# Start the second half of the first gate projection in the first k-group, keep its partial sums in the transposed-input buffer, and move the buffers and lane rates around it

A Trainium2 kernel in Tile, reviewed for correctness before it was run.

## The reference

~~~python
import math
import jax, jax.numpy as jnp
from jax import lax
import numpy as np
D_MODEL = 2048
BATCH = 1
SEQ = 256
DEPTH = 1
SSM_WIDTH = D_MODEL // 2
SSM_GROUP = 16
SSM_GROUPS = SSM_WIDTH // SSM_GROUP
SSM_STATE = 64
DT_MIN = 0.001
DT_MAX = 0.1
ATTN_HEADS = 8
HEAD_DIM = 128
ATTN_WIDTH = ATTN_HEADS * HEAD_DIM
MOBA_BLOCK = 256
MOBA_TOPK = 3
Q_BLOCK = 128
REL_BUCKETS = 32
REL_MAX_DIST = 128
D_FF = 4 * D_MODEL
N_MOD = 6
EPS = 1e-6
NEG_INF = -1e30
IN_WIDTH = SSM_WIDTH + 3 * ATTN_WIDTH + 2 * D_MODEL
kernel_name = "hybrid_s5_moba_gated_block"
def rms_norm(x, g):
    x32 = x.astype(jnp.float32)
    y = x32 * lax.rsqrt(jnp.mean(x32 * x32, axis=-1, keepdims=True) + EPS)
    return (y * g.astype(jnp.float32)).astype(x.dtype)
def _ssm_combine(lhs, rhs):
    a_re1, a_im1, b_re1, b_im1 = lhs
    a_re2, a_im2, b_re2, b_im2 = rhs
    a_re = a_re2 * a_re1 - a_im2 * a_im1
    a_im = a_re2 * a_im1 + a_im2 * a_re1
    b_re = a_re2 * b_re1 - a_im2 * b_im1 + b_re2
    b_im = a_re2 * b_im1 + a_im2 * b_re1 + b_im2
    return (a_re, a_im, b_re, b_im)
def s5_branch(u, a_re, a_im, log_dt, b_re, b_im, c_re, c_im, d_skip, w_glu, b_glu):
    bsz, seq_len, _ = u.shape
    f32 = jnp.float32
    u32 = u.astype(f32).reshape(bsz, seq_len, SSM_GROUPS, SSM_GROUP)
    a_re = a_re.astype(f32)
    a_im = a_im.astype(f32)
    dt = jnp.exp(log_dt.astype(f32))[:, None]
    mag = jnp.exp(dt * a_re)
    abar_re = mag * jnp.cos(dt * a_im)
    abar_im = mag * jnp.sin(dt * a_im)
    den = a_re * a_re + a_im * a_im
    p_re = abar_re - 1.0
    f_re = (p_re * a_re + abar_im * a_im) / den
    f_im = (abar_im * a_re - p_re * a_im) / den
    b_re = b_re.astype(f32)
    b_im = b_im.astype(f32)
    bbar_re = f_re[..., None] * b_re - f_im[..., None] * b_im
    bbar_im = f_re[..., None] * b_im + f_im[..., None] * b_re
    bu_re = jnp.einsum('blgp,gnp->blgn', u32, bbar_re)
    bu_im = jnp.einsum('blgp,gnp->blgn', u32, bbar_im)
    a_seq_re = jnp.broadcast_to(abar_re, bu_re.shape)
    a_seq_im = jnp.broadcast_to(abar_im, bu_im.shape)
    _, _, s_re, s_im = lax.associative_scan(
        _ssm_combine, (a_seq_re, a_seq_im, bu_re, bu_im), axis=1)
    y = (jnp.einsum('blgn,gpn->blgp', s_re, c_re.astype(f32))
         - jnp.einsum('blgn,gpn->blgp', s_im, c_im.astype(f32)))
    y = y.reshape(bsz, seq_len, SSM_WIDTH) + d_skip.astype(f32) * u32.reshape(bsz, seq_len, SSM_WIDTH)
    y = jax.nn.gelu(y).astype(u.dtype)
    return y * jax.nn.sigmoid(y @ w_glu + b_glu)
def t5_bucket(rel):
    n = jnp.maximum(rel, 0)
    max_exact = REL_BUCKETS // 2
    nf = jnp.maximum(n, 1).astype(jnp.float32)
    large = max_exact + (jnp.log(nf / max_exact) / math.log(REL_MAX_DIST / max_exact)
                         * (REL_BUCKETS - max_exact)).astype(jnp.int32)
    large = jnp.minimum(large, REL_BUCKETS - 1)
    return jnp.where(n < max_exact, n, large)
def moba_attention(q, k, v, rel_bias):
    bsz, seq_len = q.shape[0], q.shape[1]
    n_blk = -(-seq_len // MOBA_BLOCK)
    pad = n_blk * MOBA_BLOCK - seq_len
    n_sel = min(MOBA_TOPK, n_blk - 1)
    q = q.transpose(0, 2, 1, 3)
    k = jnp.pad(k.transpose(0, 2, 1, 3), ((0, 0), (0, 0), (0, pad), (0, 0)))
    v = jnp.pad(v.transpose(0, 2, 1, 3), ((0, 0), (0, 0), (0, pad), (0, 0)))
    kb = k.reshape(bsz, ATTN_HEADS, n_blk, MOBA_BLOCK, HEAD_DIM)
    vb = v.reshape(bsz, ATTN_HEADS, n_blk, MOBA_BLOCK, HEAD_DIM)
    kmean = jnp.mean(kb.astype(jnp.float32), axis=3).astype(k.dtype)
    bias_table = rel_bias.T
    head_ix = jnp.arange(ATTN_HEADS)
    n_qblk = seq_len // Q_BLOCK
    scale = HEAD_DIM ** -0.5
    blk_off = jnp.arange(MOBA_BLOCK)
    def one_block(i):
        b = i // n_qblk
        q0 = (i % n_qblk) * Q_BLOCK
        own = q0 // MOBA_BLOCK
        qc = lax.dynamic_slice_in_dim(lax.dynamic_index_in_dim(q, b, 0, keepdims=False),
                                      q0, Q_BLOCK, axis=1)
        kb_b = lax.dynamic_index_in_dim(kb, b, 0, keepdims=False)
        vb_b = lax.dynamic_index_in_dim(vb, b, 0, keepdims=False)
        q_pos = q0 + jnp.arange(Q_BLOCK)
        k_own = lax.dynamic_index_in_dim(kb_b, own, 1, keepdims=False)
        v_own = lax.dynamic_index_in_dim(vb_b, own, 1, keepdims=False)
        rel_own = q_pos[:, None] - (own * MOBA_BLOCK + blk_off)[None, :]
        s_own = (jnp.einsum('hqd,hsd->hqs', qc, k_own).astype(jnp.float32) * scale
                 + bias_table[:, t5_bucket(rel_own)].astype(jnp.float32))
        s_own = jnp.where(rel_own[None] >= 0, s_own, NEG_INF)
        if n_sel == 0:
            p = jax.nn.softmax(s_own, axis=-1).astype(v.dtype)
            return jnp.einsum('hqs,hsd->hqd', p, v_own)
        gate = jnp.einsum('hqd,hnd->hqn', qc, kmean[b]).astype(jnp.float32)
        gate = jnp.where(jnp.arange(n_blk) < own, gate, NEG_INF)
        _, sel = lax.top_k(gate, n_sel)
        valid = jnp.arange(n_sel) < own
        kg = kb_b[head_ix[:, None, None], sel]
        vg = vb_b[head_ix[:, None, None], sel]
        rel_sel = q_pos[None, :, None, None] - (sel[..., None] * MOBA_BLOCK + blk_off)
        s_sel = (jnp.einsum('hqd,hqksd->hqks', qc, kg).astype(jnp.float32) * scale
                 + bias_table[head_ix[:, None, None, None], t5_bucket(rel_sel)].astype(jnp.float32))
        s_sel = jnp.where(valid[None, None, :, None], s_sel, NEG_INF)
        s = jnp.concatenate([s_sel.reshape(ATTN_HEADS, Q_BLOCK, n_sel * MOBA_BLOCK), s_own], axis=-1)
        p = jax.nn.softmax(s, axis=-1).astype(v.dtype)
        p_sel = p[..., :n_sel * MOBA_BLOCK].reshape(ATTN_HEADS, Q_BLOCK, n_sel, MOBA_BLOCK)
        return (jnp.einsum('hqks,hqksd->hqd', p_sel, vg)
                + jnp.einsum('hqs,hsd->hqd', p[..., n_sel * MOBA_BLOCK:], v_own))
    o = lax.map(one_block, jnp.arange(bsz * n_qblk))
    o = o.reshape(bsz, n_qblk, ATTN_HEADS, Q_BLOCK, HEAD_DIM).transpose(0, 1, 3, 2, 4)
    return o.reshape(bsz, seq_len, ATTN_WIDTH)
def setup_inputs(seed: int = 0) -> dict:
    key = jax.random.key(seed)
    ks = jax.random.split(key, 24)
    f32 = jnp.float32
    nrm = lambda k, shape, s: jax.random.normal(k, shape, f32) * s
    n_idx = jnp.arange(SSM_STATE, dtype=f32)
    a_re = -0.5 + nrm(ks[4], (DEPTH, SSM_GROUPS, SSM_STATE), 0.01)
    a_im = math.pi * n_idx + nrm(ks[5], (DEPTH, SSM_GROUPS, SSM_STATE), 0.01)
    log_dt = jax.random.uniform(ks[6], (DEPTH, SSM_GROUPS), f32,
                                math.log(DT_MIN), math.log(DT_MAX))
    return {
        "x": nrm(ks[0], (BATCH, SEQ, D_MODEL), 1.0),
        "c": nrm(ks[1], (BATCH, D_MODEL), 1.0),
        "rel_bias": nrm(ks[2], (REL_BUCKETS, ATTN_HEADS), 0.5),
        "w_ada": nrm(ks[3], (DEPTH, D_MODEL, N_MOD * D_MODEL), 0.5 * D_MODEL ** -0.5),
        "b_ada": nrm(ks[7], (DEPTH, N_MOD * D_MODEL), 0.02),
        "norm_mix_g": 1.0 + nrm(ks[8], (DEPTH, D_MODEL), 0.02),
        "w_in": nrm(ks[9], (DEPTH, D_MODEL, IN_WIDTH), D_MODEL ** -0.5),
        "ssm_a_re": a_re,
        "ssm_a_im": a_im,
        "ssm_log_dt": log_dt,
        "ssm_b_re": nrm(ks[10], (DEPTH, SSM_GROUPS, SSM_STATE, SSM_GROUP), (2 * SSM_GROUP) ** -0.5),
        "ssm_b_im": nrm(ks[11], (DEPTH, SSM_GROUPS, SSM_STATE, SSM_GROUP), (2 * SSM_GROUP) ** -0.5),
        "ssm_c_re": nrm(ks[12], (DEPTH, SSM_GROUPS, SSM_GROUP, SSM_STATE), (2 * SSM_STATE) ** -0.5),
        "ssm_c_im": nrm(ks[13], (DEPTH, SSM_GROUPS, SSM_GROUP, SSM_STATE), (2 * SSM_STATE) ** -0.5),
        "ssm_d": nrm(ks[14], (DEPTH, SSM_WIDTH), 1.0),
        "w_glu": nrm(ks[15], (DEPTH, SSM_WIDTH, SSM_WIDTH), SSM_WIDTH ** -0.5),
        "b_glu": nrm(ks[16], (DEPTH, SSM_WIDTH), 0.02),
        "w_proj_ssm": nrm(ks[17], (DEPTH, SSM_WIDTH, D_MODEL), SSM_WIDTH ** -0.5),
        "w_proj_attn": nrm(ks[18], (DEPTH, ATTN_WIDTH, D_MODEL), ATTN_WIDTH ** -0.5),
        "w_out": nrm(ks[19], (DEPTH, D_MODEL, D_MODEL), D_MODEL ** -0.5),
        "norm_mlp_g": 1.0 + nrm(ks[20], (DEPTH, D_MODEL), 0.02),
        "w_ff1": nrm(ks[21], (DEPTH, D_MODEL, D_FF), D_MODEL ** -0.5),
        "w_ff2": nrm(ks[22], (DEPTH, D_FF, D_MODEL), D_FF ** -0.5),
        "norm_final_g": 1.0 + nrm(ks[23], (D_MODEL,), 0.02),
    }
def reference(x, c, rel_bias, w_ada, b_ada, norm_mix_g, w_in, ssm_a_re, ssm_a_im, ssm_log_dt,
              ssm_b_re, ssm_b_im, ssm_c_re, ssm_c_im, ssm_d, w_glu, b_glu, w_proj_ssm,
              w_proj_attn, w_out, norm_mlp_g, w_ff1, w_ff2, norm_final_g):
    bsz, seq_len, _ = x.shape
    split_at = [SSM_WIDTH, SSM_WIDTH + ATTN_WIDTH, SSM_WIDTH + 2 * ATTN_WIDTH,
                SSM_WIDTH + 3 * ATTN_WIDTH, SSM_WIDTH + 3 * ATTN_WIDTH + D_MODEL]
    c_act = jax.nn.silu(c)
    for l in range(DEPTH):
        mod = c_act @ w_ada[l] + b_ada[l]
        sh1, sc1, g1, sh2, sc2, g2 = [m[:, None, :] for m in jnp.split(mod, N_MOD, axis=-1)]
        h = rms_norm(x, norm_mix_g[l]) * (1.0 + sc1) + sh1
        proj = h @ w_in[l]
        u, q, k, v, ga, gb = jnp.split(proj, split_at, axis=-1)
        y_ssm = s5_branch(u, ssm_a_re[l], ssm_a_im[l], ssm_log_dt[l], ssm_b_re[l], ssm_b_im[l],
                          ssm_c_re[l], ssm_c_im[l], ssm_d[l], w_glu[l], b_glu[l])
        shp = (bsz, seq_len, ATTN_HEADS, HEAD_DIM)
        y_att = moba_attention(q.reshape(shp), k.reshape(shp), v.reshape(shp), rel_bias)
        merged = (jax.nn.sigmoid(ga) * (y_ssm @ w_proj_ssm[l])
                  + jax.nn.sigmoid(gb) * (y_att @ w_proj_attn[l]))
        x = x + g1 * (merged @ w_out[l])
        h2 = rms_norm(x, norm_mlp_g[l]) * (1.0 + sc2) + sh2
        x = x + g2 * (jnp.square(jax.nn.relu(h2 @ w_ff1[l])) @ w_ff2[l])
    return rms_norm(x, norm_final_g)
_drawn_inputs = setup_inputs
def setup_inputs(seed=0):
    import zlib
    import numpy as np
    out = dict(_drawn_inputs(seed))
    spreads = {}
    factors = {'rel_bias': 3.412,
     'norm_mix_g': 8.0,
     'ssm_a_re': 64.0,
     'ssm_a_im': 64.0,
     'ssm_log_dt': 64.0,
     'ssm_b_re': 64.0,
     'ssm_b_im': 64.0,
     'ssm_c_re': 64.0,
     'ssm_c_im': 64.0,
     'w_glu': 2.732,
     'b_glu': 64.0,
     'norm_mlp_g': 6.184,
     'norm_final_g': 8.323}
    for name, (base, spread) in spreads.items():
        noise = np.random.default_rng([zlib.crc32(name.encode()), seed]).standard_normal(out[name].shape)
        drawn = base * np.exp(spread * noise) if base else spread * noise
        out[name] = __import__('jax').numpy.asarray(drawn.astype(out[name].dtype))
    for name, factor in factors.items():
        out[name] = (out[name] * factor).astype(out[name].dtype)
    return out
~~~

## The kernel before

This version passed the check below.

Parts that the change does not touch are left out, as marked.

~~~python
import math
from contextlib import ExitStack, nullcontext
import numpy as np
import concourse.bacc as bacc
import concourse.bass as bass
import concourse.tile as tile
from concourse import mybir
from concourse.bass_utils import run_bass_kernel_spmd as _run
from concourse.masks import make_identity
F32 = mybir.dt.float32
F32R = mybir.dt.float32r
I32 = mybir.dt.int32
AF = mybir.ActivationFunctionType
OP = mybir.AluOpType
AX = mybir.AxisListType
P = 128
S = 256
D = 2048
KT = D // P
DFF = 8192
H = 8
EPS = 1e-6
NEG = -1e30
MAGIC = 12582912.0
LOG2E = 1.4426950408889634
LN2H = 0.693145751953125
LN2L = math.log(2.0) - LN2H
INV2PI = 1.0 / (2.0 * math.pi)
PI1 = 6.28125
PI2 = float(np.float32(np.round((2 * math.pi - PI1) * 2.0 ** 20) / 2.0 ** 20))
PI3 = 2 * math.pi - PI1 - PI2
SIN2PI = 2.0 * math.pi * (1.0 - 2.0 ** -21)
GELU_A = math.sqrt(0.044715)
GELU_B = math.sqrt(2.0 / math.pi)
VL = 383
OFF = 300
HOT = 4000
OF1 = 3000
SR1 = .27
SR2 = 1.4
SC = 1.0
NS = 2
SL = 18
R1 = .92
R2 = .56
R3 = .0
R4 = .5
RS0 = .6
RS1 = .3
RS2 = .3
RS3 = .7
GR = (4, 6, 6)
RAT = 1.5
RSS = .43
RPA = .75
RWO = .6
RM = 1.05
NP = 4
TW = 3
TF = 3
def _bucket_onehot():
    d = np.arange(256)
    nf = np.maximum(d, 1).astype(np.float32)
    large = 16 + (np.log(nf / np.float32(16)) / np.float32(math.log(8.0)) * np.float32(16)).astype(np.int32)
    b = np.where(d < 16, d, np.minimum(large, 31))
    oh = np.zeros((32, VL), np.float32)
    oh[b, 255 - d] = 1.0
    return oh
class Kern:
    def __init__(self, ctx, tc, a, out):
        self.tc, self.nc, self.a, self.out = tc, tc.nc, a, out
        e = ctx.enter_context
        self.cp = e(tc.tile_pool(name="cp", bufs=1))
        self.big = e(tc.tile_pool(name="big", bufs=1))
        self.wp = e(tc.tile_pool(name="wp", bufs=3))
        self.ps = e(tc.tile_pool(name="ps", bufs=1, space=bass.MemoryType.PSUM))
        self.dr = e(tc.tile_pool(name="dr", bufs=1, space=bass.MemoryType.DRAM))
        self.lanes = {}
        self.early = True
        self.last = self.gate = self.hgate = self.agate = None
# ... lines 81 to 86 left out
    def bank(self, name):
        return self.ps.tile([P, 512], F32, name=name, tag="mm", bufs=5)
    def four(self, name):
        if self.turn is None:
            return [self.bank(f"{name}{b}") for b in range(4)]
        self.turn = not self.turn
        if self.turn:
            return [self.bank(f"{name}{b}") for b in range(4)]
        return [self.bank(f"{name}0")] + [self.aux(f"{name}{b}") for b in range(1, 4)]
    def aux(self, name):
        return self.ps.tile([P, 512], F32, name=name, tag="ax", bufs=3)
    def tmp(self, name):
        return self.bank(name) if self.early else self.aux(name)
    def slot(self, tag, shape, dt=F32, name=None):
        return self.big.tile(shape, dt, name=name or tag, tag=tag, bufs=1)
# ... lines 102 to 105 left out
    def idle(self, n):
        o = self.aux("unread")[:, 0:S]
        for _ in range(n):
            with self.after(self.adac):
                self.nc.tensor.matmul(o, self.whi[:, 0:P], self.whi[:, 0:S], start=True, stop=True)
    def lane(self, name, jobs, rate, credit=0.0):
        self.lanes[name] = [list(jobs), rate, credit]
    def pace(self, name, rate):
# ... lines 114 to 124 left out
    def load(self, src, kt, c0):
        w = self.wp.tile([P, 1024], F32, name="wraw", tag="wraw", bufs=7)
        if isinstance(kt, list):
            rows = src[kt[0] * P:(kt[0] + 2) * P, c0:c0 + 512].rearrange("(k p) c -> p k c", p=P)
            self.last = self.nc.sync.dma_start(w.rearrange("p (k c) -> p k c", k=2), rows)
        else:
            self.last = self.nc.sync.dma_start(w, src[kt * P:(kt + 1) * P, c0:c0 + 1024])
        return w
    def split(self, hi, lo, src):
        with self.after(self.hgate):
            h = self.nc.scalar.copy(hi, src)
        with self.after(self.gate):
            s = self.nc.vector.tensor_sub(lo, src, hi.bitcast(F32))
        self.done.append((s, h))
        return s
    def stream(self, src, kts, c0, homes=()):
        homes = list(homes)
        for kt in kts:
            with self.tc.high_priority(offset=OFF):
                w = self.load(src, kt, c0)
                if homes:
                    hi, lo = homes.pop(0)
                else:
                    hi = self.wp.tile([P, 1024], F32R, name="whi", tag="whi", bufs=4)
                    lo = self.wp.tile([P, 1024], F32R, name="wlo", tag="wlo", bufs=4)
                self.gate, self.hgate = self.gates.pop(0) if self.gates else (None, None)
                self.split(hi, lo, w)
                self.gate = self.hgate = None
            if not isinstance(kt, list):
                self.want(kt)
            yield kt, hi, lo
            self.step()
    def gemm_t(self, src, kts, c0, xh, xl, koff=0, mid={}, homes=()):
        nc = self.nc
        banks = self.four("pt")
        n = len(kts)
        for i, (kt, hi, lo) in enumerate(self.stream(src, kts, c0, homes)):
            kx = kt - koff
            if i in mid:
                mid[i]()
            for blk in range(8):
                o = banks[blk // 2][:, (blk % 2) * S:(blk % 2 + 1) * S]
# ... lines 167 to 171 left out
                if blk == 3:
                    self.mid = self.mm
            self.whi = hi
        return banks
    def gemm_d(self, src, kts, c0, x2):
        nc = self.nc
        banks = self.four("pd")
        pairs = self.pairs(list(kts))
        n = len(pairs)
        for i, (ks, hi, lo) in enumerate(self.stream(src, pairs, c0)):
            for blk in range(4):
                for k, kt in enumerate(ks):
# ... lines 184 to 188 left out
        return banks
    def gemm_n(self, src, kts, c0, xh, xl, koff=0, tail=1):
        nc = self.nc
        banks = self.four("pn")
        n = len(kts)
        held, prev = [], None
        for i, unit in enumerate(self.stream(src, kts, c0)):
            u = (i,) + unit
            held.append(u)
# ... lines 198 to 214 left out
    def ada_first(self, j, kt, done, home=None, gate=None):
# ... lines 216 to 218 left out
        def load(i):
            if home is None:
                w = st[i] = self.wp.tile([P, 1024], F32, name="wraw", tag="wraw", bufs=7)
            else:
                w = st[i] = home[i]
            with self.after(self.last):
                ld = nc.sync.dma_start(w, self.a["wan"][j, kt, i])
            if self.early or home is not None:
                self.last = ld
        def total(i):
# ... lines 229 to 237 left out
            if i == 1:
                acc = self.s4[:, 512 + P * n:640 + P * n]
                self.acopy = nc.scalar.copy(acc, p)
                st["acc"], st["last"] = acc, m
        def fold(gate=None):
# ... lines 243 to 247 left out
    def ada_job(self, vec, k0, n, done, ring=None):
        nc, v = self.nc, self.nc.vector
        pc = self.cp.tile([P, 2 * n], F32, name="pc", tag=f"pc{n}", bufs=3)
        st = {}
        def load(i):
            w = st[i] = ring.pop(0) if ring else self.wp.tile([P, 1024], F32, name="wraw", tag="wraw", bufs=7)
# ... lines 254 to 258 left out
        def total(i):
# ... lines 260 to 263 left out
            if i == 2 * n - 1:
                s = self.cp.tile([P, n], F32, name="pcs", tag=f"pcs{n}", bufs=2)
# ... lines 266 to 268 left out
    def shift_job(self, row, wb):
        nc, v = self.nc, self.nc.vector
        st = {}
        def load(i):
            w = st[i] = self.wp.tile([P, 1024], F32, name="wraw", tag="wraw", bufs=7)
# ... lines 274 to 283 left out
    def ada_wide(self, vec, k0, n, done, ring):
        nc, v = self.nc, self.nc.vector
        pc = self.cp.tile([P, n], F32, name="pw", tag=f"pw{n}", bufs=3)
# ... lines 287 to 308 left out
    def ringed(self, units, free):
# ... lines 310 to 327 left out
        return jobs
    def ada_bcast(self, cols, dst, gate=None):
        p = self.aux("adab")
        for i in range(4):
            with self.after(gate):
                self.nc.tensor.matmul(p[:, i * P:(i + 1) * P], cols[:, i:i + 1].to_broadcast([P, P]), self.ident,
                                      start=True, stop=True)
        self.nc.scalar.copy(dst, p)
    def col(self, name, n):
        return self.cp.tile([P, n], F32, name=name, tag=name)
# ... lines 338 to 366 left out
    def load_x(self):
        self.x = self.slot("X16", [P, 2, D], name="x")
        def piece(t, c):
            with self.after(None if self.early else self.last):
                self.nc.sync.dma_start(self.x[:, t, c], self.a["x"][0, t * P:(t + 1) * P, c])
        return [lambda t=t, c=c: piece(t, slice(c, c + 1024)) for c in (0, 1024) for t in range(2)]
    def rstd(self, ss, n, name):
        nc = self.nc
        v = self.cp.tile([P, n], F32, name=name + "v", tag=name + "v")
        s = self.cp.tile([P, n], F32, name=name + "s", tag=name + "s")
        t = self.cp.tile([P, n], F32, name=name + "t", tag=name + "t")
# ... lines 378 to 406 left out
    def make_h1(self, k0, A, B, n=2):
        nc = self.nc
        h = self.big.tile([P, 2, S], F32, name="htmp", tag="htmp", bufs=1)
# ... lines 410 to 414 left out
    def bias_prep(self):
# ... lines 416 to 418 left out
        vec = self.cp.tile([P, 3, H], F32, name="bvec", tag="bvec")
        rb = self.cp.tile([32, H], F32, name="rb", tag="rb")
# ... lines 421 to 428 left out
    def bias_write(self):
# ... lines 430 to 433 left out
        row = self.dr.tile([1, 3 * P * H], F32, name="scr1")
        nc.gpsimd.dma_start(row[0].rearrange("(c p h) -> p c h", p=P, h=H), vec)
        self.scr = self.dr.tile([32, 3 * P * H], F32, name="scr")
# ... lines 437 to 466 left out
    def ssm_params(self):
# ... lines 468 to 503 left out
        AB = self.col("AB", 128)
        A = AB.rearrange("p (c k j) -> p c k j", c=2, k=2)
# ... lines 506 to 575 left out
    def ssm_build1(self, part):
        c = self.cmp
        if part == 1:
            self.drain(5)
            self.bp = self.slot("VT", [P, 2, 32, 4, 16], name="bp")
        bp = self.bp if part else None
        A1, A2 = [(self.Are[:, k], self.Aim[:, k]) for k in range(2)]
        if part == 0:
            return self.cmul(c[:, 2], c[:, 3], self.fr, self.fi, c[:, 0], c[:, 1])
        elif part < 3:
            x = (c[:, 2], c[:, 3]) if part == 1 else (bp[:, 0, :, 3], bp[:, 1, :, 3])
            return self.cmul(bp[:, 0, :, 4 - part], bp[:, 1, :, 4 - part], *A1, *x)
        else:
            return self.cmul(bp[:, 0, :, 0:2], bp[:, 1, :, 0:2], *A2, bp[:, 0, :, 2:4], bp[:, 1, :, 2:4])
    def ssm_build2(self, i, b):
# ... lines 591 to 593 left out
        for k in range(8):
            for h in range(2):
                q = slice(64 * h, 64 * h + 64)
                nc.tensor.matmul(p[q, k * 64:(k + 1) * 64], self.VT[q, i, 8 * b + k, :], self.ident[q, q],
                                 start=True, stop=True)
        nc.scalar.copy(self.VT[:, i, 8 * b:8 * b + 8, :], p.rearrange("q (k n) -> q k n", n=64))
    def ssm_build3(self, part):
        c = self.cc
# ... lines 602 to 606 left out
    def ssm_build4(self):
# ... lines 608 to 613 left out
        def spread(b):
            nr = self.tt[:, b % 2].rearrange("p (i j s c) -> p i j s c", i=2, s=4, c=16)
            for i in range(2):
                nc.scalar.copy(nr[:, i], self.cmp[:, 2 + i, 8 * b:8 * b + 8, None, :].to_broadcast([P, 8, 4, 16]))
        def block(b):
            nr = self.tt[:, b % 2].rearrange("p (i j s c) -> p i j s c", i=2, s=4, c=16)
# ... lines 620 to 640 left out
    def ssm_builds(self):
        return ([self.bias_prep, self.ssm_load_bc] + [lambda: None] * 3 + [self.bias_write]
                + sum([self.parts(self.ssm_build1, i) for i in range(4)], []) + [self.ssm_cc]
                + sum([self.parts(self.ssm_build3, i) for i in (0, 1)], [])
                + [lambda i=i, b=b: self.ssm_build2(i, b) for i in range(2) for b in range(4)] + self.ssm_build4())
    def pairs(self, kts):
        return [kts[i:i + 2] for i in range(0, len(kts), 2)]
    def make_h(self, x, kts, A, B, gate=None, to=None):
        nc = self.nc
        self.h_lo = []
        ah, al = to or (self.ah, self.al)
        for ks in self.pairs(kts):
            p = self.tmp("trh")
# ... lines 654 to 658 left out
            h = self.big.tile([P, 2, S], F32, name="htmp", tag="htmp", bufs=1)
# ... lines 660 to 665 left out
            o = slice(ks[0], ks[-1] + 1)
            self.h_lo.append(self.split(ah[:, o, :], al[:, o, :], h[:, 0:len(ks), :]))
    def attn1(self, h):
        nc, v = self.nc, self.nc.vector
        s = self.asc[:, h % 2, 0:384]
        qT, kT = self.qk[:, 0, h, :], self.qk[:, 1, h, :]
        p = self.aux("sco")
# ... lines 673 to 677 left out
        st = self.cp.tile([P, 6], F32, name="ast", tag="ast", bufs=2)
# ... lines 679 to 685 left out
    def attn2(self, h):
        nc = self.nc
        s, pT = self.asc[:, h % 2, 0:384], self.asc[:, h % 2, 384:768]
        p2 = self.aux("ptr")
        for i in range(3):
            nc.tensor.transpose(p2[:, i * P:(i + 1) * P], s[:, i * P:(i + 1) * P], self.ident)
        nc.scalar.copy(pT, p2[:, 0:384])
    def attn3(self, h):
        nc = self.nc
        pT = self.asc[:, h % 2, 384:768]
        p3 = self.aux("pav")
        hs = slice(h * P, (h + 1) * P)
        nc.tensor.matmul(p3[:, 0:S], self.v[:, 0, hs], pT[:, 0:S], start=True, stop=True)
        nc.tensor.matmul(p3[:, P:S], self.v[:, 1, hs], pT[:, S:384], start=False, stop=True,
                         skip_group_check=True)
        nc.scalar.copy(self.yatt[:, h, :], p3[:, 0:S])
    def attn_jobs(self):
        def job(*fs):
# ... lines 704 to 720 left out
    def hop_in(self):
        self.U2 = self.slot("S4", [P, 4, 512], name="u2")
        self.hop(False, self.nc.gpsimd)
    def hop_out(self):
# ... lines 725 to 780 left out
    def ssm_ys(self, b):
        nc = self.nc
        p = self.aux("ys")
        for k in range(8):
            c = slice(k * 64, (k + 1) * 64)
            j = 4 * k + b
            for i in range(3):
                for h in range(2):
# ... lines 789 to 792 left out
                    else:
                        nc.tensor.matmul(p[q, c], self.RT[q, j, :], self.U2[q, b, c], start=False, stop=True)
        nc.scalar.copy(self.U2[:, b, :], p)
    def ssm_gelu(self):
        nc, v = self.nc, self.nc.vector
        for h in range(4):
            y = self.U2[:, h, :]
            t = self.big.tile([P, 512], F32, name="gt", tag="htmp", bufs=1)
# ... lines 801 to 806 left out
    def body(self):
        nc, a, v = self.nc, self.a, self.nc.vector
        with self.hot():
            self.s4 = self.slot("S4", [P, 2048], name="s4")
            self.tz0 = self.slot("T", [P, 2048], name="tz0")
            rc = self.tz0[:, 1408:1424]
# ... lines 813 to 817 left out
            nc.scalar.activation(self.col("dum0", 1), self.eps, AF.Silu)
            x = self.x = self.slot("X16", [P, KT, S], name="xt")
            for i in range(4):
                nc.sync.dma_start(x[:, 4 * i:4 * i + 4, :], a["xt"][:, 4 * i:4 * i + 4, :])
            self.cz = self.tz0[:, 1536:2048].rearrange("p (k m) -> p k m", k=KT)
            nc.gpsimd.memset(self.cz, 0.0)
            nc.scalar.activation(rc, rc, AF.Silu)
# ... lines 825 to 830 left out
        self.consts()
        A1, B1 = self.col("A1", KT), self.col("B1", KT)
        A2, B2 = self.col("A2", KT), self.col("B2", KT)
        def fin_scale(vec, A, g, k0, n):
            s = slice(k0, k0 + n)
# ... lines 836 to 854 left out
        def totals(parts):
# ... lines 856 to 858 left out
            for units, fold, last in parts:
                fold(parts[1][2]())
        win = a["w_in"][0]
        with self.tc.high_priority(offset=OF1):
            self.norm1()
            a2 = self.slot("A2", [P, 2, KT, S], F32R, name="ah")
            self.ah, self.al = a2[:, 0], a2[:, 1]
            parts0 = modn(0)
            for units, fold, last in parts0:
# ... lines 868 to 880 left out
        def follow(kt):
            def f():
                with self.tc.high_priority(offset=OF1):
                    parts = modn(kt, homes[kt], (self.mid, self.mm))
                    for units, fold, last in parts:
                        for ld, tot in units:
                            ld()
                    self.scale1(kt, n=1)
                    totals(parts)
                    self.idle(8)
                    self.make_h1(kt, A1, B1, 1)
                    self.gates = [(None, self.acopy)] + ([(None, self.done[-1][1])] * 3 if kt == 3 else [])
            return f
        self.early = False
        self.qk = self.slot("S1", [P, 2, 8, S], name="qk")
        self.v = self.slot("SV", [P, 2, 1024], name="v")
        self.uT = self.slot("S3", [P, 4, 8, 64], name="uT")
        def qk_evac(i, banks, add):
            for b in range(4):
                d = self.qk[:, i, 2 * b:2 * b + 2, :]
                src = banks[b].rearrange("p (k s) -> p k s", s=S)
                if add:
                    v.tensor_add(d, d, src)
                else:
                    nc.scalar.copy(d, src)
        def v_evac(banks, add):
            for b in range(4):
                d = self.v[:, b // 2, (b % 2) * 512:(b % 2 + 1) * 512]
                if add:
                    v.tensor_add(d, d, banks[b])
                else:
                    nc.scalar.copy(d, banks[b])
        def u_evac(banks, add):
            for b in range(4):
                d = self.uT[:, :, 2 * b:2 * b + 2, :]
                src = banks[b].rearrange("p (k c s) -> p s k c", k=2, s=4)
                if add:
                    v.tensor_add(d, d, src)
                else:
                    nc.scalar.copy(d, src)
        gpart = {}
        def g_evac(banks, add):
            if add:
                self.ga = self.slot("X16", [P, KT, S], name="ga")
            else:
                gpart["p"] = self.slot("S4", [P, 8, S], name="gp")
            for b in range(4):
                s = slice(2 * b, 2 * b + 2)
                src = banks[b].rearrange("p (k s) -> p k s", s=S)
                if add:
                    v.tensor_add(self.ga[:, s, :], gpart["p"][:, s, :], src)
                else:
                    nc.scalar.copy(gpart["p"][:, s, :], src)
        g1t = {}
        def gcol(vec, ch, acc):
            s = self.cp.tile([P, 4], F32, name="gc", tag=f"gc{ch}", bufs=1)
            v.tensor_add(s, acc, self.bada[vec][:, 4 * ch:4 * ch + 4])
            return s
        def fin_g1(ch):
            def f(acc):
                g1t[ch] = gcol(2, ch, acc)
            return f
        def g1_row(ch):
            while ch not in g1t:
                self.lanes["ada"][0].pop(0)()
            if ch == 0:
                g1t["t"] = self.slot("S4", [P, D], name="g1b")
            self.ada_bcast(g1t[ch], g1t["t"][:, ch * 512:(ch + 1) * 512])
        late = self.ahead(mod2(0) + sum([self.ada_job(2, 4 * ch, 4, fin_g1(ch)) for ch in range(4)], [])
                          + mod2(1) + mod2(2) + mod2(3))
        def qkvu(which, g0, g1):
            kts = range(groups[g0][0], sum(groups[g1]))
            if which < 2:
                qk_evac(which, self.gemm_t(win, kts, 1024 + 1024 * which, self.ah, self.al), g0)
            elif which == 2:
                v_evac(self.gemm_n(win, kts, 3072, self.ah, self.al), g0)
            elif which == 4:
                g_evac(self.gemm_t(win, kts, 4096, self.ah, self.al), g0)
            else:
                u_evac(self.gemm_t(win, kts, 0, self.ah, self.al), g0)
        ready = [0, 2]
        def hjob(k0):
            def f():
                self.make_h1(k0, A1, B1)
                ready.append(k0)
                if k0 == 8:
                    self.lanes["ada"][1] = R2
                if k0 == 14:
                    self.lanes["ada"][1] = R3
                    self.lanes["ssm"][1] = SR2
            return f
        def want(kt):
            while kt // 2 >= len(ready):
                self.lanes["ada"][0].pop(0)()
        self.want = want
        nop = lambda: None
        units = []
        wide = [h[:, 2 * i:2 * i + 2, :].rearrange("p k c -> p (k c)") for h in (hv, hq) for i in range(2)]
        ring = wide * 3 + wide[2:4] * 6
        for k0 in range(4, KT, 2):
            units += mod1(k0, 2, ring) + [(None, hjob(k0))]
        free = {None: range(4)}
        free.update({i: (i + 4,) for i in range(8)})
        free.update({i: (i + 2,) for i in range(10, 22)})
        def drain(n):
            while len(ready) < n:
                self.lanes["ada"][0].pop(0)()
        self.drain = drain
        self.lane("second", [follow(kt) for kt in (1, 2, 3)], 1.0)
        self.lane("xr", [nop] * 3 + [lambda k0=k0: self.scale1(k0, self.done[-1][0]) for k0 in range(4, KT, 2)], .5)
        jobs = self.ringed(units, free)
        self.lane("ada", [nop] * 3 + jobs[0:1] + [nop] * 2 + jobs[1:] + late, R1)
        self.lane("ssm", [nop] * SL + self.ssm_builds(), 1.0)
        for u in ((0, 0, 0), (1, 0, 0), (2, 0, 0), (3, 0, 0), (4, 0, 1), (3, 1, 1), (2, 1, 1), (1, 1, 1), (0, 1, 2),
                  (4, 2, 2), (3, 2, 2)):
            qkvu(*u)
            if u == (4, 0, 1):
                self.lanes["ssm"][1] = SR1
        self.want = lambda kt: None
        self.hop_in()
        self.flush("ssm")
        self.lanes["ada"][1] = R4
        self.bias_load()
        qkvu(1, 2, 2)
        qkvu(2, 2, 2)
        ga = self.ga
        self.asc = ga[:, 8:14, :].rearrange("p k s -> p (k s)").rearrange("p (i n) -> p i n", i=2)
        self.yatt = self.slot("S5", [P, 8, S], name="yatt")
        gb = self.slot("S1", [P, KT, S], name="gb")
        tabs = {}
        def start():
            self.ssm_start()
            tabs[0] = self.ssm_table(0)
        def scan(b):
            self.ssm_scan(b)
        bgl = []
        for b in range(4):
            bgl += [lambda b=b: self.ssm_in(b, tabs), lambda b=b: scan(b)]
            if b:
                bgl.append(lambda b=b: self.ssm_ys(b - 1))
        bgl.append(lambda: self.ssm_ys(3))
        bgl.append(self.ssm_gelu)
        bgl.append(self.hop_out)
        self.lane("m", self.attn_jobs() + [start], RAT, 1.0)
        self.lanes["ada"][1] = RS0
        def to_ssm():
            self.flush("m")
            self.lane("m", bgl, RSS)
            self.lanes["ada"][1] = RS1
        for i in range(1, 4):
            if i == 3:
                self.lanes["ada"][1] = RS2
            dst, c0 = ((ga, 4096), (ga, 5120), (gb, 6144), (gb, 7168))[i]
            banks = self.gemm_t(win, range(KT), c0, self.ah, self.al, mid={8: to_ssm} if i == 1 else {})
            for b in range(4):
                nc.scalar.copy(dst[:, (i % 2) * 8 + 2 * b:(i % 2) * 8 + 2 * b + 2, :],
                               banks[b].rearrange("p (k s) -> p k s", s=S))
        self.flush("m")
        self.lanes["ada"][1] = RS3
        def sig(t, q):
            d = t[:, 4 * q:4 * q + 4, :].rearrange("p k s -> p (k s)")
            with self.after(self.done[-1][1]):
                nc.scalar.activation(d, d, AF.Sigmoid)
        self.lane("sig", [lambda t=t, q=q: sig(t, q) for t in (gb, ga) for q in range(4)], 1.0)
        yh = self.slot("SV", [P, 8, S], F32R, name="yh")
        yl = self.slot("T", [P, 8, S], F32R, name="yl")
        for k in range(4):
            self.split(yh[:, 2 * k:2 * k + 2], yl[:, 2 * k:2 * k + 2], self.yatt[:, 2 * k:2 * k + 2])
        def proj_attn(cg):
            banks = self.gemm_t(a["w_proj_attn"][0], range(8), cg * 1024, yh, yl)
            for b in range(4):
                d = gb[:, cg * 8 + 2 * b:cg * 8 + 2 * b + 2, :].rearrange("p k s -> p (k s)")
                v.tensor_mul(d, d, banks[b])
        proj_attn(0)
        self.lanes["ada"][1] = RPA
        yy = self.slot("VT", [P, 2, 8, S], F32R, name="yy")
        yT = self.yT.rearrange("p s k c -> p k s c")
        sc4 = lambda z: z.rearrange("p k (s c) -> p k s c", s=4)
        self.gate, self.hgate = self.done[-4]
        for k in range(4):
            self.split(sc4(yy[:, 0, 2 * k:2 * k + 2]), sc4(yy[:, 1, 2 * k:2 * k + 2]), yT[:, 2 * k:2 * k + 2])
        self.gate = self.hgate = None
        banks = self.gemm_t(a["w_glu"][0], range(8), 0, yy[:, 0], yy[:, 1])
        gg = self.slot("QT", [P, 2, 8, S], F32R, name="gg")
        sg = self.slot("S5", [P, 4, 2, S], name="sg")
        for b in range(4):
            t = sg[:, b]
            for k in range(2):
                nc.scalar.activation(t[:, k], banks[b][:, k * S:(k + 1) * S], AF.Sigmoid,
                                     bias=self.bglu[:, 2 * b + k:2 * b + k + 1])
            s = slice(2 * b, 2 * b + 2)
            v.tensor_mul(sc4(t), sc4(t), yT[:, s])
            self.split(gg[:, 0, s], gg[:, 1, s], t)
        proj_attn(1)
        m2 = self.slot("A2", [P, 2, KT, S], F32R, name="mh")
        mh, ml = m2[:, 0], m2[:, 1]
        for cg in range(2):
            banks = self.gemm_t(a["w_proj_ssm"][0], range(8), cg * 1024, gg[:, 0], gg[:, 1])
            for b in range(4):
                s = slice(cg * 8 + 2 * b, cg * 8 + 2 * b + 2)
                d = ga[:, s, :]
                dk = d.rearrange("p k (c s) -> p k s c", s=4)
                v.tensor_mul(dk, dk, banks[b].rearrange("p (k s c) -> p k s c", k=2, s=4))
                v.tensor_add(d, d, gb[:, s, :])
                self.split(mh[:, s], ml[:, s], d)
        self.lane("x", self.load_x(), .25, -.5)
        self.lane("g1", [lambda ch=ch: g1_row(ch) for ch in range(4)], .25)
        self.lanes["ada"][1] = RWO
        x1 = self.x
        xs = self.slot("S1", [P, 2, D], name="xs")
        sq = self.col("sq", 8)
        for cg in range(2):
            if cg:
                self.pin(nc.scalar.activation(self.col("dum1", 1), self.eps, AF.Sqrt))
                hp = self.slot("T", [P, 2, 4, S], F32R, name="hp")
                self.lane("hp", [lambda k0=k0: self.make_h(x1, range(k0, k0 + 2), A2, None, self.mm, (hp[:, 0], hp[:, 1]))
                                 for k0 in (0, 2)], .25)
                self.lane("pace", [lambda: self.pace("ada", .8)] + [nop] * 9 + [lambda: self.pace("ada", .2)], 1.0)
            banks = self.gemm_n(a["w_out"][0], range(KT), cg * 1024, mh, ml, tail=TW if cg else 1)
            self.flush("x", "g1")
            if cg:
                self.flush("hp")
            with self.hot():
                for b in range(4):
                    t, c = b // 2, slice(cg * 1024 + (b % 2) * 512, cg * 1024 + (b % 2) * 512 + 512)
                    tmp = xs[:, t, c]
                    self.pin(v.tensor_mul(tmp, banks[b], g1t["t"][:, c]))
                    self.pin(v.tensor_add(x1[:, t, c], x1[:, t, c], tmp))
                    nc.scalar.activation(tmp, x1[:, t, c], AF.Square,
                                         accum_out=sq[:, t * 4 + cg * 2 + b % 2:t * 4 + cg * 2 + b % 2 + 1])
        def scale2(c, act, gate):
            for t in range(2):
                o, i_ = xs[:, t, c * 512:(c + 1) * 512], x1[:, t, c * 512:(c + 1) * 512]
                if t and act:
                    nc.scalar.activation(o, i_, AF.Copy, scale=rs2[:, t:t + 1])
                else:
                    with self.after(gate):
                        last = v.tensor_scalar(o, i_, rs2[:, t:t + 1], None, op0=OP.mult)
            return last
        with self.hot():
            ss2 = self.col("ss2", 2)
            self.pin(v.reduce_sum(ss2, sq.rearrange("p (t c) -> p t c", t=2), axis=AX.X))
            rs2 = self.rstd(ss2, 2, "r2")
            a2 = self.slot("A2", [P, 2, KT, S], F32R, name="h2h")
            self.ah, self.al = a2[:, 0], a2[:, 1]
            s0 = scale2(0, 0, None)
            s1 = scale2(1, 0, s0)
# ... lines 1128 to 1136 left out
        def h_second():
            with self.hot():
                p = self.aux("rrow")
                for t in range(2):
                    with self.after(self.mm):
                        nc.tensor.matmul(p[:, t * P:(t + 1) * P], rs2[:, t:t + 1].to_broadcast([P, P]), self.ident,
                                         start=True, stop=True)
                nc.scalar.copy(self.R, p[:, 0:S])
                self.make_h(xs, range(4, 8), A2, B2, self.mm)
                hs["h1"] = self.agate = self.h_lo[-1]
                self.gates += [self.done[-1]] * 2
        g2b = self.slot("S3", [P, D], name="g2b")
        g2d = self.dr.tile([1, D], F32, name="g2d")
# ... lines 1150 to 1159 left out
        def square(g, f, t, b):
            last = self.done[-1][1]
            for k in range(2):
                q = t[:, b, k * S:(k + 1) * S]
                if g:
                    q = t[:, b] if k == 0 else None
                if q is not None:
                    with self.after(last):
                        nc.scalar.activation(q, q, AF.Relu, bias=0.0 if g else wb[:, 2 * b + k:2 * b + k + 1])
            nc.scalar.activation(t[:, b], t[:, b], AF.Square)
            self.split(f[:, 0, 2 * b:2 * b + 2].rearrange("p k s -> p (k s)"),
                       f[:, 1, 2 * b:2 * b + 2].rearrange("p k s -> p (k s)"), t[:, b])
        self.lane("act", [], 1.0)
        def ff1(g, k0=0, part=None):
            f = self.slot(("VT", "QT")[(1 - g if g < 2 else g) % 2], [P, 2, 8, S], F32R, name="ff")
            ffs[g] = f
            t = part if part is not None else self.slot(("T", "SV")[g % 2], [P, 4, 512], name="fr")
            for h in range(2):
                banks = self.gemm_d(w1, range(k0, KT), g * 1024 + 512 * h, a2)
                for b in range(4):
                    q = t[:, 2 * h + b // 2, (b % 2) * S:(b % 2 + 1) * S]
                    if part is not None:
                        v.tensor_add(q, q, banks[b][:, 0:S])
                        v.tensor_add(q, q, banks[b][:, S:2 * S])
                    else:
                        nc.scalar.copy(q, banks[b][:, S:2 * S])
                        v.tensor_add(q, q, banks[b][:, 0:S])
                self.flush("act")
                self.lane("act", [nop, nop] + [lambda b=b: square(g, f, t, b) for b in (2 * h, 2 * h + 1)], 1.0)
        fq = self.col("fq", 8)
        def final(t):
# ... lines 1191 to 1202 left out
        def ff2(g):
            if g == 7:
                self.flush("act")
            f = ffs.pop(g)
            for cg in range(2):
                banks = self.gemm_n(w2, range(8 * g, 8 * g + 8), cg * 1024, f[:, 0], f[:, 1], koff=8 * g,
                                    tail=TF if g == 7 and cg else 1)
                for b in range(4):
                    t, c = b // 2, slice(cg * 1024 + (b % 2) * 512, cg * 1024 + (b % 2) * 512 + 512)
                    d = acc[:, t, c]
                    if g == 1:
                        nc.scalar.copy(d, banks[b])
                    elif g < 7:
                        v.tensor_add(d, d, banks[b])
                        if g == 6:
                            v.tensor_mul(d, d, g2b[:, c])
                            v.tensor_add(x1[:, t, c], x1[:, t, c], d)
                    else:
                        with self.hot():
                            v.tensor_mul(d, banks[b], g2b[:, c])
                            v.tensor_add(x1[:, t, c], x1[:, t, c], d)
                            nc.scalar.activation(d, x1[:, t, c], AF.Square,
                                                 accum_out=fq[:, t * 4 + cg * 2 + b % 2:t * 4 + cg * 2 + b % 2 + 1])
                        if cg == 0:
                            v.tensor_mul(x1[:, t, c], x1[:, t, c], gfb[:, c])
                        elif b % 2:
                            final(t)
        parts = []
        self.lanes["ada"][1] = 0.0
        for g in range(NP):
            part = self.slot(("S4", "T", "SV", "S5")[g], [P, 4, 512], name="part")
            if g:
                banks = self.gemm_t(w1, range(0, 8), g * 1024, self.ah, self.al)
            else:
                wh, wl = [self.slot(n, [P, 4, 1024], F32R, name="wf") for n in ("VT", "QT")]
                banks = self.gemm_t(w1, range(0, 4), 0, hp[:, 0], hp[:, 1], mid={2: h_first, 3: h_second},
                                    homes=[(wh[:, k, :], wl[:, k, :]) for k in range(4)])
            for b in range(4):
                if g:
                    nc.scalar.copy(part[:, b, :], banks[b])
                else:
                    with self.after(hs["h0"]):
# ... lines 1245 to 1255 left out
        self.flush()
        self.lane("shift", self.ahead(self.shift_job(b2r, wb)), .34)
        for c in (2, 3):
            self.make_h(xs, range(4 * c, 4 * c + 4), A2, B2)
        self.lane("ada", late2, 0.3)
        acc = None
        self.turn = False
# ... lines 1263 to 1280 left out
_INS = ["x", "c", "rel_bias", "w_in", "w_glu", "w_proj_ssm", "w_proj_attn", "w_out", "w_ff1", "w_ff2", "norm_final_g"]
def _layouts(i):
# ... lines 1283 to 1289 left out
    c = [f("ssm_c_" + s).reshape(32, 2, 16, 64).transpose(1, 3, 0, 2).reshape(P, 32, 16) for s in ("re", "im")]
    return {"xt": f("x").T.reshape(KT, P, S).transpose(1, 0, 2), "wat": f("w_ada").T,
            "cols": np.concatenate(cols).T, "spar": np.concatenate(spar).T,
            "ccol": f("c").reshape(KT, P).T,
            "wan": np.stack([f("w_ada")[:, j * D:j * D + 512].reshape(2, 8, P, 4, P).transpose(3, 0, 2, 1, 4)
                             .reshape(4, 2, P, 1024) for j in (0, 1)]),
            "w1t": f("w_ff1")[0:512, 0:1024].T.reshape(4, 2, P, 512).transpose(0, 2, 1, 3).reshape(4, P, 1024),
            "bt": np.stack(b, 1), "ct": np.stack(c, 1)}
def kernel(**inputs):
# ... lines 1299 to 1303 left out
    for name, arr in host.items():
        arrays[f"in_{name}_dram"] = arr
        aps[name] = nc.dram_tensor(f"in_{name}_dram", arr.shape, mybir.dt.from_np(arr.dtype),
                                   kind="ExternalInput").ap()
    out = nc.dram_tensor("out_0_dram", (1, S, D), F32, kind="ExternalOutput").ap()
# ... lines 1309 to 1313 left out
~~~

## The change

The change splits the `w_in` columns from 5120 the way u, q, k, v and the other gate half are already split. The first four k-tiles are multiplied early, as extra tensor work while later h tiles are still being prepared, and the other twelve follow after attention starts. The partial sums go into the lower half of the transposed x buffer once those k-tiles have been turned into h, so `ga` becomes an alias of `self.x` and its two halves swap places. The attention scratch, which used to sit in `ga[:, 8:14]`, gets its own tile under tag `S4`, and `SL` and `R1` are retuned for the four extra steps.

~~~diff
--- before.py
+++ after.py
@@ -39,10 +39,10 @@
 SR1 = .27
 SR2 = 1.4
 SC = 1.0
 NS = 2
-SL = 18
-R1 = .92
+SL = 21
+R1 = .76
 R2 = .56
 R3 = .0
 R4 = .5
 RS0 = .6
@@ -919,19 +919,26 @@
                 else:
                     nc.scalar.copy(d, src)
         gpart = {}
         def g_evac(banks, add):
-            if add:
-                self.ga = self.slot("X16", [P, KT, S], name="ga")
-            else:
+            if not add:
                 gpart["p"] = self.slot("S4", [P, 8, S], name="gp")
             for b in range(4):
                 s = slice(2 * b, 2 * b + 2)
                 src = banks[b].rearrange("p (k s) -> p k s", s=S)
                 if add:
-                    v.tensor_add(self.ga[:, s, :], gpart["p"][:, s, :], src)
+                    v.tensor_add(self.ga[:, 8 + 2 * b:10 + 2 * b, :], gpart["p"][:, s, :], src)
                 else:
                     nc.scalar.copy(gpart["p"][:, s, :], src)
+        def g2_evac(banks, add):
+            self.drain(4)
+            for b in range(4):
+                d = self.ga[:, 2 * b:2 * b + 2, :]
+                src = banks[b].rearrange("p (k s) -> p k s", s=S)
+                if add:
+                    v.tensor_add(d, d, src)
+                else:
+                    nc.scalar.copy(d, src)
         g1t = {}
         def gcol(vec, ch, acc):
             s = self.cp.tile([P, 4], F32, name="gc", tag=f"gc{ch}", bufs=1)
             v.tensor_add(s, acc, self.bada[vec][:, 4 * ch:4 * ch + 4])
@@ -947,16 +954,18 @@
                 g1t["t"] = self.slot("S4", [P, D], name="g1b")
             self.ada_bcast(g1t[ch], g1t["t"][:, ch * 512:(ch + 1) * 512])
         late = self.ahead(mod2(0) + sum([self.ada_job(2, 4 * ch, 4, fin_g1(ch)) for ch in range(4)], [])
                           + mod2(1) + mod2(2) + mod2(3))
-        def qkvu(which, g0, g1):
+        def qkvu(which, g0, g1, mid={}):
             kts = range(groups[g0][0], sum(groups[g1]))
             if which < 2:
                 qk_evac(which, self.gemm_t(win, kts, 1024 + 1024 * which, self.ah, self.al), g0)
             elif which == 2:
                 v_evac(self.gemm_n(win, kts, 3072, self.ah, self.al), g0)
             elif which == 4:
                 g_evac(self.gemm_t(win, kts, 4096, self.ah, self.al), g0)
+            elif which == 5:
+                g2_evac(self.gemm_t(win, kts, 5120, self.ah, self.al, mid=mid), g0)
             else:
                 u_evac(self.gemm_t(win, kts, 0, self.ah, self.al), g0)
         ready = [0, 2]
         def hjob(k0):
@@ -985,14 +994,15 @@
         def drain(n):
             while len(ready) < n:
                 self.lanes["ada"][0].pop(0)()
         self.drain = drain
+        self.ga = self.x
         self.lane("second", [follow(kt) for kt in (1, 2, 3)], 1.0)
         self.lane("xr", [nop] * 3 + [lambda k0=k0: self.scale1(k0, self.done[-1][0]) for k0 in range(4, KT, 2)], .5)
         jobs = self.ringed(units, free)
         self.lane("ada", [nop] * 3 + jobs[0:1] + [nop] * 2 + jobs[1:] + late, R1)
         self.lane("ssm", [nop] * SL + self.ssm_builds(), 1.0)
-        for u in ((0, 0, 0), (1, 0, 0), (2, 0, 0), (3, 0, 0), (4, 0, 1), (3, 1, 1), (2, 1, 1), (1, 1, 1), (0, 1, 2),
+        for u in ((0, 0, 0), (1, 0, 0), (2, 0, 0), (3, 0, 0), (5, 0, 0), (4, 0, 1), (3, 1, 1), (2, 1, 1), (1, 1, 1), (0, 1, 2),
                   (4, 2, 2), (3, 2, 2)):
             qkvu(*u)
             if u == (4, 0, 1):
                 self.lanes["ssm"][1] = SR1
@@ -1003,9 +1013,9 @@
         self.bias_load()
         qkvu(1, 2, 2)
         qkvu(2, 2, 2)
         ga = self.ga
-        self.asc = ga[:, 8:14, :].rearrange("p k s -> p (k s)").rearrange("p (i n) -> p i n", i=2)
+        self.asc = self.slot("S4", [P, 2, 768], name="asc")
         self.yatt = self.slot("S5", [P, 8, S], name="yatt")
         gb = self.slot("S1", [P, KT, S], name="gb")
         tabs = {}
         def start():
@@ -1026,23 +1036,23 @@
         def to_ssm():
             self.flush("m")
             self.lane("m", bgl, RSS)
             self.lanes["ada"][1] = RS1
-        for i in range(1, 4):
-            if i == 3:
+        qkvu(5, 1, 2, {8: to_ssm})
+        for i in range(2):
+            if i:
                 self.lanes["ada"][1] = RS2
-            dst, c0 = ((ga, 4096), (ga, 5120), (gb, 6144), (gb, 7168))[i]
-            banks = self.gemm_t(win, range(KT), c0, self.ah, self.al, mid={8: to_ssm} if i == 1 else {})
+            banks = self.gemm_t(win, range(KT), 6144 + 1024 * i, self.ah, self.al)
             for b in range(4):
-                nc.scalar.copy(dst[:, (i % 2) * 8 + 2 * b:(i % 2) * 8 + 2 * b + 2, :],
+                nc.scalar.copy(gb[:, i * 8 + 2 * b:i * 8 + 2 * b + 2, :],
                                banks[b].rearrange("p (k s) -> p k s", s=S))
         self.flush("m")
         self.lanes["ada"][1] = RS3
         def sig(t, q):
             d = t[:, 4 * q:4 * q + 4, :].rearrange("p k s -> p (k s)")
             with self.after(self.done[-1][1]):
                 nc.scalar.activation(d, d, AF.Sigmoid)
-        self.lane("sig", [lambda t=t, q=q: sig(t, q) for t in (gb, ga) for q in range(4)], 1.0)
+        self.lane("sig", [lambda t=t, q=q: sig(t, q) for t, q in [(gb, q) for q in range(4)] + [(ga, q) for q in (2, 3, 0, 1)]], 1.0)
         yh = self.slot("SV", [P, 8, S], F32R, name="yh")
         yl = self.slot("T", [P, 8, S], F32R, name="yl")
         for k in range(4):
             self.split(yh[:, 2 * k:2 * k + 2], yl[:, 2 * k:2 * k + 2], self.yatt[:, 2 * k:2 * k + 2])
@@ -1077,9 +1087,9 @@
         for cg in range(2):
             banks = self.gemm_t(a["w_proj_ssm"][0], range(8), cg * 1024, gg[:, 0], gg[:, 1])
             for b in range(4):
                 s = slice(cg * 8 + 2 * b, cg * 8 + 2 * b + 2)
-                d = ga[:, s, :]
+                d = ga[:, 8 - 8 * cg + 2 * b:10 - 8 * cg + 2 * b, :]
                 dk = d.rearrange("p k (c s) -> p k s c", s=4)
                 v.tensor_mul(dk, dk, banks[b].rearrange("p (k s c) -> p k s c", k=2, s=4))
                 v.tensor_add(d, d, gb[:, s, :])
                 self.split(mh[:, s], ml[:, s], d)
~~~

## The check

The check is the build for the chip, then a run in the instruction-level simulator with its race detector on. The run must end, and the outputs must be finite and agree with the reference within bounds. The ways it can end:

A. it passes
B. a data race: two accesses to the same memory (SBUF, PSUM or DRAM) that nothing orders, a PSUM bank conflict among them
C. a semaphore race: a wait that different increments can meet, or an increment or clear that is not ordered with a wait and can change what the wait sees
D. deadlock or hang: instructions wait on each other for ever, whether the build finds the cycle, the simulator stops, or the run times out
E. NaN or inf turns up in an output or on the way
F. wrong values: finite, but they differ from the reference by more than the check allows
G. a read of memory that was never written or still holds another tile's data, or an access out of bounds
H. the build refuses the kernel: no space, an operand or instruction that the hardware rules do not allow, or a check of the builder such as low-precision accumulation
I. the chip stops the program with an error

## The review, before the run

**`ga` as an alias of x.** `g2_evac` overwrites `ga[:, 0:8]`, which is x for kt 0..7. `self.drain(4)` forces `ready` to four entries (0, 2, 4, 6), so `make_h1` for kt 0..7 is traced before the copies. Tile orders the write after those reads because both use one tile.

Another writer of x is `scale1` in lane "xr": three nops and six jobs at rate .5. The visible rate implies about 18 steps. Five units of four k-tiles give 20 steps before the first `g2_evac`, so no late scaling should hit a partial sum. The upper half is written at `(4, 2, 2)`, when `want` has already forced every h. Safe.

**Swapped halves.** Columns 4096 go to `ga[:, 8:16]` and columns 5120 to `ga[:, 0:8]`. The merge uses `8 - 8 * cg + 2 * b`, giving 8..15 for cg 0 and 0..7 for cg 1. The sigmoid list covers all four quarters of `ga`. Safe.

**Accumulation.** `(5, 0, 0)` covers kt 0..3 and copies. `qkvu(5, 1, 2, ...)` covers kt 4..15 and adds, since g0 is 1. Twelve iterations include index 8, so `to_ssm` runs. Safe.

**Rates.** `SL` 21 over 30 steps leaves nine ssm jobs before `SR1`, against eight in 26 steps before. `ssm_build1` part 1 still calls `self.drain(5)` before it takes `VT`. Safe.

**Tag `S4`, the place that deserves the least trust.** `slot` passes `bufs=1`, so one tile holds `S4` at a time. Its users in code order are now `s4`, `gp`, `u2`, `asc`, `g1b` and `part`.

- `hop_in` runs before `asc` is made. It executes `self.U2 = self.slot("S4", [P, 4, 512], name="u2")` and fills it from `uT`.
- U2 is not finished there. `ssm_ys` reads `self.U2[q, b, c]` as a matmul operand and writes `nc.scalar.copy(self.U2[:, b, :], p)`. `ssm_gelu` then takes `self.U2[:, h, :]`. All of this is in `bgl`.
- `asc = self.slot("S4", [P, 2, 768], name="asc")` is first written by `attn1`. The attention jobs are in lane "m", and `to_ssm` flushes that lane before it installs `bgl`.

U2 is therefore written before attention and needed after it, while `asc` lives in between. U2 needs 2048 fp32 per partition and `asc` 1536, in one slot of 2048. The old code avoided this by placing `asc` in the unused upper half of `ga`.

Tile releases a tile after all of its accessors, so the first write of `asc` waits for the last use of U2 in the `bgl` jobs.

Reordering the SSM work ahead of attention cannot save it. `attn1` takes an `aux` bank for `sco`, and its results go to `asc`. `attn2` takes an `aux` bank for `ptr`, whose first write is a transpose that reads `asc`. `ssm_ys` takes its bank `ys` from the same tag `ax`, which has three slots and whose tiles are first written in code order.

The cycle is: `asc` waits for U2's release, U2's release waits for `ys`, `ys` waits behind `ptr` in the `ax` order, and `ptr` waits for `asc`. No visible line breaks it. The build should find it.

**Other failure kinds.** The `asc` shape matches the old view `[P, 2, 768]`, so the attention slices are legal. No new dtype or operand form appears. Tile generates the semaphores, and both aliased uses of x are tracked on one tile, so a race is unlikely. `load_x` later takes a fresh `X16` tile and leaves the local `ga` intact. The numerics change only in where the k sum is split.

Chances: A 6%, B 1%, C 1%, D 85%, E 1%, F 2%, G 2%, H 2%, I 0%.

Forecast: D

## The result

The version deadlocked.

~~~text
DeadlockException: Deadlock detected!
Tile rw_3951 (needed by I-4090, InstTensorTensor from kernel.py::757) is waiting for a slot of tag 'SV' of pool 'big' (bufs=1); all of that tag's slots are held by v_315.
Tile tbl_3953 (needed by I-3955, InstTensorTensor from kernel.py::735) is waiting for a slot of tag 'T' of pool 'big' (bufs=1); all of that tag's slots are held by tz_3180.
Tile asc_3506 (needed by I-3546, InstTensorScalarPtr from kernel.py::676) is waiting for a slot of tag 'S4' of pool 'big' (bufs=1); all of that tag's slots are held by u2_3147.
Tile gb_3508 (needed by I-4850, InstTensorCopy from kernel.py::1046) is waiting for a slot of tag 'S1' of pool 'big' (bufs=1); all of that tag's slots are held by qk_314.
Tile pt1_4855 (needed by I-4870, InstMatmult from kernel.py::169) is waiting for a slot of tag 'mm' of pool 'ps' (bufs=5); all of that tag's slots are held by pt0_4134, pt0_4854, pt1_4135, pt2_4136, pt3_4137.
Tile whi_5038 (needed by I-5040, InstTensorCopy from kernel.py::135) is waiting for a slot of tag 'whi' (without tag= or offset=, a tile's tag is its name) of pool 'wp' (bufs=4); all of that tag's slots are held by whi_4860, whi_4937, whi_4967, whi_4997.
Tile wraw_5289 (needed by I-5290, InstDMACopy from kernel.py::131) is waiting for a slot of tag 'wraw' (without tag= or offset=, a tile's tag is its name) of pool 'wp' (bufs=7); all of that tag's slots are held by wraw_5025, wraw_5036, wraw_5066, wraw_5146, wraw_5176, wraw_5206, wraw_5259.
If the tiles on a line above must be live at the same time, raise bufs= for their tag or give some of them another tag.
  line 1319, in kernel: with tile.TileContext(nc, schedule_with_timeline_sim=True) as tc, ExitStack() as ctx:
~~~

## The repair

A later version passed the same check. Against the failing version:

~~~diff
--- before.py
+++ after.py
@@ -1008,19 +1008,19 @@
                 self.lanes["ssm"][1] = SR1
         self.want = lambda kt: None
         self.hop_in()
         self.flush("ssm")
         self.lanes["ada"][1] = R4
         self.bias_load()
         qkvu(1, 2, 2)
         qkvu(2, 2, 2)
         ga = self.ga
-        self.asc = self.slot("S4", [P, 2, 768], name="asc")
+        self.asc = self.slot("S3", [P, 2, 768], name="asc")
         self.yatt = self.slot("S5", [P, 8, S], name="yatt")
         gb = self.slot("S1", [P, KT, S], name="gb")
         tabs = {}
         def start():
             self.ssm_start()
             tabs[0] = self.ssm_table(0)
         def scan(b):
             self.ssm_scan(b)
         bgl = []
~~~

## Why

**The fault.** The line is `self.asc = self.slot("S4", [P, 2, 768], name="asc")`. `slot` passes `bufs=1`, so tag `S4` holds one tile at a time. In code order:

1. `hop_in` makes `u2` under `S4` and fills it.
2. `asc` is made under the same tag. Attention writes and reads it through `attn1`, `attn2` and `attn3`.
3. `to_ssm` runs `self.flush("m")`, which finishes the attention jobs, and then installs `bgl`. There `ssm_ys` and `ssm_gelu` still use `self.U2`.

The holder `u2` is therefore first written before the waiter `asc`, and its last uses come after every use of `asc`. Tile releases a tile only after all its accessors. The first write of `asc` thus waits for SSM work that stands behind attention. The tool prints this: `Tile asc_3506 (needed by I-3546, InstTensorScalarPtr from kernel.py::676)` waits for `S4`, held by `u2_3147`.

**What closes the loop.** That wait is fatal if U2's late users in turn wait, by any path, for work that needs `asc`. Two candidates follow, and the `T` line further down may be a third.

- *Printed.* `rw_3951` wants `SV`, held by `v_315`. `attn3` reads `self.v` together with `pT`, a part of `asc`, so `v` cannot be released while `asc` has no slot. That the work on U2 needs `rw` is likely, but line 757 is left out.
- *From visible code.* `ssm_ys` takes `ys` from tag `ax` after `attn2` takes `ptr`. First writes within a tag keep code order, and the first write of `ptr` reads `asc`. The message has no `ax` line. That fits a `ptr` that lacks its data and not a slot, but does not prove it.

**Most of the other lines follow from it.**

- `gb_3508` waits for `S1`, held by `qk_314`, which `attn1` reads.
- The first write of `gb` is the copy for `i` = 0, `b` = 0, named I-4850. Banks `pt0_4134` to `pt3_4137`, made earlier in code order, hold that GEMM's result.
- `pt0_4854`, numbered just after the four copies, is then the first bank of `i` = 1 and the fifth `mm` slot. `pt1_4855` finds none.
- The `whi` and `wraw` rings fill behind it.
- `tbl_3953` waits for `T`, held by `tz_3180`. The code that makes `tz` is left out, so whether this line is a consequence or a further leg of the loop is not shown.

**Why a new home was needed.** The old `asc` lay in `ga[:, 8:14]`, which stayed unused until after attention. Now `(4, 2, 2)` fills `ga[:, 8:16]` before attention, and `ga[:, 0:8]` holds the partial sums of columns 5120.

**The repair.** It changes one token: `"S4"` becomes `"S3"`. `asc` then follows `uT` in code order, and the last visible write of `uT` is the `(3, 2, 2)` evacuation just before `hop_in`. `hop` is left out, but it presumably reads `uT` there. The first write of `asc` then no longer waits for U2's release, and U2 keeps its slot through `ssm_gelu`. This is a cure: the two tiles that must live together no longer share a slot. `uT` is 4 * 8 * 64 = 2048 fp32 per partition and `asc` is 1536, so `S3` does not grow.

The repaired version passed with the rest of the change untouched. `g2_evac`, `drain(4)`, `self.ga = self.x`, the swapped halves, the sigmoid order, `SL` and `R1` therefore did not have to change for the deadlock to go.

**Not settled.** The evidence does not say which of these loops the scheduler met first. That all readers of `uT` come before attention, or do not need it, is supported only by the pass.

## On a chip

The kernel never reaches a chip, because the exception is raised when the `TileContext` closes during the build. The conflict is real all the same: carried out as waits it could never be met, and the Trainium skill page "Debugging Trainium Hangs" lists an unsatisfiable set of dependencies as a cause of hangs. Dropping the wait would let `asc` overwrite up to 1536 of the 2048 words per partition of U2 before `ssm_ys` reads them; this rests on the code and was not run.

## The review in hindsight

The review named the fault and the letter. The deciding step was to list the users of `S4` in code order and see that U2 is "written before attention and needed after it, while `asc` lives in between". It then asked whether reordering could rescue the schedule, which makes the difference between a delay and a deadlock.

Its closing loop runs through tag `ax` (`ptr` before `ys`). That follows from visible code and the ordering rule, but the message does not print it. The message prints `rw_3951` against `v_315`, and `tbl_3953` against `tz_3180`, which may be a leg too. `v` and its reader `attn3` are visible, but the code that makes `rw`, `tbl` and `tz` is left out, so the visible lines could not have given either conflict.

The aliasing of x, the swapped halves, the accumulation and the rates were judged safe. The later version bears this out: it kept all of them and passed.

## What to carry to other kernels

When a change gives a scratch tile a new tag in a one-slot pool, list all tiles of that tag in code order, with the first write and the last use of each. If the earlier tile's last use stands after the new tile's first write in code order, look for a shared slot, bank order or data dependency that makes that last use wait for work on the new tile; one such tie is a deadlock. For another home, check that the tag's current tile has its last use before the new tile's first write, that the tag's next tile can wait for the new one, and that the slot is large enough. In the tool's message, look for the line whose holder is used again after the waiter, because many of the other lines can be backed-up consequences.
